# A change to a kernel

A Trainium2 kernel in Tile. Each change is traced through the code before it is run; then its result is given, and at the end why.

## The inputs

From the reference program:

~~~python
D_MODEL = 1024
BATCH = 1
SEQ = 256
DEPTH = 2
F32 = jnp.float32
CHUNK = 64
MIX_HALF = D_MODEL // 2
A_HEADS = 4
A_DK = MIX_HALF // A_HEADS
A_DV = MIX_HALF // A_HEADS
B_HEADS = 4
B_DK = MIX_HALF // (2 * B_HEADS)
B_DV = MIX_HALF // B_HEADS
GLA_LOWRANK = 16
GLA_GATE_NORMALIZER = 16.0
C_HEADS = 4
C_DK = MIX_HALF // (2 * C_HEADS)
C_DV = MIX_HALF // C_HEADS
ROPE_THETA = 10000.0
D_HEADS = 4
D_DK = MIX_HALF // D_HEADS
D_DV = MIX_HALF // D_HEADS
CONV_WIDTH = 3
N_EXPERTS = 16
N_GROUPS = 4
EXPERTS_PER_GROUP = N_EXPERTS // N_GROUPS
TOP_K = 2
D_EXPERT = D_MODEL
DISPATCH_BLOCK = 128
ALPHA = (2.0 * DEPTH) ** 0.25
BETA = (8.0 * DEPTH) ** -0.25
N_AB = (DEPTH + 1) // 2
N_CD = DEPTH // 2
LN_EPS = 1e-5
NORM_EPS = 1e-6
AB_SPLITS = (A_HEADS * A_DK, A_HEADS * A_DK, A_HEADS * A_DK, A_HEADS * A_DV, A_HEADS * A_DV,
             B_HEADS * B_DK, B_HEADS * B_DK, B_HEADS * B_DV, B_HEADS * B_DV, GLA_LOWRANK, GLA_LOWRANK)
AB_VALUE_COLS = (3, 7)
~~~

The reference program's inputs, by name, type and shape:

~~~text
x: float32 [1, 256, 1024]
ab_w_in: float32 [1, 1024, 4128]
ab_b_in: float32 [1, 4128]
hgrn_lb: float32 [3, 512]
gla_gk_up: float32 [1, 2, 16, 256]
gla_gk_b: float32 [1, 2, 256]
hgrn_norm: float32 [1, 512]
gla_norm: float32 [1, 512]
ab_w_out: float32 [1, 1024, 1024]
cd_w_in: float32 [1, 1024, 3600]
cd_b_in: float32 [1, 3600]
mlstm_conv_w: float32 [1, 3, 1024]
mlstm_conv_b: float32 [1, 1024]
mlstm_fgate_b: float32 [1, 2, 4]
ret_norm: float32 [1, 512]
mlstm_norm: float32 [1, 512]
cd_w_out: float32 [1, 1024, 1024]
ln_mix_g: float32 [2, 1024]
ln_mix_b: float32 [2, 1024]
ln_ffn_g: float32 [2, 1024]
ln_ffn_b: float32 [2, 1024]
router_w: float32 [1024, 16]
router_b: float32 [16]
moe_w1: float32 [2, 16, 1024, 1024]
moe_w3: float32 [2, 16, 1024, 1024]
moe_w2: float32 [2, 16, 1024, 1024]
~~~

## The kernel

This version passes the check below. Parts that the changes do not touch are left out, as marked.

~~~python
import math
from contextlib import ExitStack, nullcontext
import numpy as np
import concourse.bass as bass
import concourse.tile as tile
from concourse import mybir
from concourse._compat import with_exitstack
F32 = mybir.dt.float32
F32R = mybir.dt.float32r
BF = mybir.dt.bfloat16
I32 = mybir.dt.int32
AF = mybir.ActivationFunctionType
OP = mybir.AluOpType
AX = mybir.AxisListType.X
ENG = mybir.EngineType
D = 1024
T = 256
NE = 16
ALPHA = 4.0 ** 0.25
LN_EPS = 1e-5
NORM_EPS = 1e-6
NEG = -1e30
RING = 23
WORK = 8
SMALL = 25
WIDE = 8
FIRST = (4, 5)
PLACE = (0, 1, 15, 14, 2, 13, 3, 12, 4, 11, 5, 6, 7, 8, 9, 10)
def _tables():
    a = np.arange(128)
    row, col = a[:, None], a[None, :]
    same = (row // 64) == (col // 64)
# ... lines 33 to 72 left out
    for g, parts in groups.items():
        at = 0
        for n, v in parts.items():
            cols[n] = (g, at, v.shape[1])
            at += v.shape[1]
        arrays[g] = np.concatenate([np.asarray(v, f) for v in parts.values()], 1)
    i = np.arange(256)[None, None, :]
# ... lines 80 to 88 left out
_TAB, _COLS = _tables()
_EXTRA = {f"tab_{n}": v for n, v in _TAB.items()}
def _bcast(ap, n, off=0):
    return bass.AP(tensor=ap.tensor, offset=ap.offset + off, ap=[[0, 128], [1, n]])
@with_exitstack
def tile_trunk(ctx, tc, x, ab_w_in, ab_b_in, hgrn_lb, gla_gk_up, gla_gk_b, hgrn_norm, gla_norm, ab_w_out,
               cd_w_in, cd_b_in, conv_w, conv_b, fgate_b, ret_norm, mlstm_norm, cd_w_out,
               ln_mix_g, ln_mix_b, ln_ffn_g, ln_ffn_b, router_w, router_b, w1, w3, w2, tab_kept, tab_ab, tab_cd, dec, out, stage=99):
    nc = tc.nc
    V, S, G, PE = nc.vector, nc.scalar, nc.gpsimd, nc.tensor
    fx = ctx.enter_context(tc.tile_pool(name="fx", bufs=1))
    rg = ctx.enter_context(tc.tile_pool(name="rg", bufs=RING))
    wk = ctx.enter_context(tc.tile_pool(name="wk", bufs=WORK))
    sm = ctx.enter_context(tc.tile_pool(name="sm", bufs=SMALL))
    wd = ctx.enter_context(tc.tile_pool(name="wd", bufs=WIDE))
    pp = ctx.enter_context(tc.tile_pool(name="pp", bufs=8, space=bass.MemoryType.PSUM))
    cnt = [0]
    def nm(s):
        cnt[0] += 1
        return f"{s}_{cnt[0]}"
    live = []
    def ring(shape, dt=F32, name="r"):
        t = rg.tile([128] + shape, dt, tag="r", name=nm(name))
        live.append(t)
        assert len(live) <= RING, [x_.name for x_ in live]
        return t
    def free(*ts):
        for t in ts:
            n = [i for i, x_ in enumerate(live) if x_ is t]
            assert n, t.name
            live.pop(n[0])
    def work(shape, dt=F32, name="w"):
        return wk.tile(shape, dt, tag="w", name=nm(name))
    def small(shape, dt=F32, name="s"):
        return sm.tile(shape, dt, tag="s", name=nm(name))
    def wide(shape, dt=F32, name="s"):
        return wd.tile(shape, dt, tag="wd", name=nm(name))
    def bank(shape=(128, 512), name="ps"):
        return pp.tile(list(shape), F32, tag="ps", name=nm(name))
    def mm(o, l, r, start, stop):
        return PE.matmul(o, l, r, start=start, stop=stop, skip_group_check=True)
    def load_rows(src, r0, name="w"):
        t = ring([2, 1024], name=name)
        src = src[:, r0:r0 + 256].rearrange("o (k p) f -> p (o k) f", p=128) if len(src.shape) == 3 else \
            src[r0:r0 + 256].rearrange("(k p) f -> p k f", p=128)
        nc.sync.dma_start(t, src)
        return t
    tabs = {"kept": fx.tile([128, _TAB["kept"].shape[1]], F32, name="kept")}
    def c(n):
        g, o, w = _COLS[n]
        return tabs[g][:, o:o + w]
    def ones():
        return c("ones").to_broadcast([128, 128])
    def load_tab(g, src, dt):
        t = ring([_TAB[g].shape[1]], dt, name="tab")
        (nc.sync if dt == F32 else nc.gpsimd).dma_start(t, src)
        tabs[g] = t
    h = ring([2, 1024], name="h")
    nc.sync.dma_start(tabs["kept"], tab_kept)
    for t in range(2):
        nc.sync.dma_start(h[:, t, :], x[0, t * 128:(t + 1) * 128, :])
    ident = c("ident")
    swap = ident.rearrange("p (b c s) -> p c b s", b=2, c=2)
    eps = fx.tile([128, 2], F32, name="eps")
    G.memset(eps[:, 0:1], LN_EPS)
    G.memset(eps[:, 1:2], NORM_EPS)
    bsel = fx.tile([128, 8], F32R, name="bsel")
    V.tensor_copy(bsel, c("bsel"))
    brows = {}
    def bias_rows(src, n):
        brow = brows[0] = work([128, 512], F32R, name="brow")
        G.tensor_scalar(brow.rearrange("p (a b) -> p a b", a=4), ident[:, None, :].to_broadcast([128, 4, 128]), 0.0,
                        None, op0=OP.mult)
        b = work([8, 512], name="b8")
        nc.sync.dma_start(b[:n], src)
        def split_(after=None):
            with tc.issue_after(after.ins) if after else nullcontext():
                V.tensor_copy(brow[0:n], b[:n])
            V.tensor_tensor(brow[32:32 + n], b[:n], brow[0:n].bitcast(F32), op=OP.subtract)
            V.tensor_copy(brow[64:64 + n], brow[0:n])
            V.tensor_copy(brow[96:96 + n], brow[32:32 + n])
        return split_
    lnc = fx.tile([128, 64], F32, name="lnc")
    rows = work([128, 3, 128], name="rows")
    def load_bank_rows(i, srcs, q):
        at = 0
        for ap, k in srcs:
            q.dma_start(rows[at:at + k, i, :], ap)
            at += k
    def bank_cols(i, n):
        ps = bank()
        PE.transpose(ps[:, :n], rows[:n, i, :], ident[:n, :n])
        return ps[:, :n]
    def ln_load():
        load_bank_rows(1, [(a.rearrange("l (r q) -> (l r) q", q=128), 16)
                           for a in (ln_mix_g, ln_mix_b, ln_ffn_g, ln_ffn_b)], G)
    def ln_params():
        V.tensor_copy(lnc, bank_cols(1, 64))
    def ln_cols(ffn, l):
        g, b = 32 * ffn + 8 * l, 32 * ffn + 16 + 8 * l
        return lnc[:, g:g + 8], lnc[:, b:b + 8]
    def split(hi, lo, src, eng=None):
        S.activation(hi, src, AF.Copy)
        return (eng or V).tensor_tensor(lo, src, hi.bitcast(F32), op=OP.subtract)
    def transposed(src, hi, lo, t, blocks):
        ts = slice(t * 128, (t + 1) * 128)
        for b, cols in blocks:
            ps = bank()
            for k in range(4):
                PE.transpose(ps[:, k * 128:(k + 1) * 128], cols[:, k * 128:(k + 1) * 128], ident)
            last = split(hi[:, 4 * b:4 * b + 4, ts], lo[:, 4 * b:4 * b + 4, ts],
                         ps.rearrange("p (k t) -> p k t", k=4))
        return last
    def halves(t):
        return [(b, h[:, t, b * 512:(b + 1) * 512]) for b in range(2)]
    class Proj:
        def __init__(self, src, jobs, xh, xl, ahead, engines):
            self.src, self.jobs, self.xh, self.xl = src, jobs, xh, xl
            self.raw, self.pieces, self.ahead, self.engines = {}, {}, ahead, engines
            self.most, self.reserve = 4, 0
            self.loaded = self.conv = self.held = 0
            self.parts, self.order = [], []
            for j, job in enumerate(jobs):
                small_ = job[1] <= 64
                self.parts += [(j, 0, 8)] if small_ else [(j, 0, 4), (j, 4, 4)]
                self.order += [(j, 0, 8)] if small_ else [(j, k, 2) for k in range(0, 8, 2)]
        def load(self, most, reserve=0):
            while self.loaded < len(self.parts) and self.held < most and len(live) < RING - reserve:
                j, k0, n = self.parts[self.loaded]
                c0, w = self.jobs[j][:2]
                t = ring([n, w], name="wc")
                nc.sync.dma_start(t, self.src[k0 * 128:(k0 + n) * 128, c0:c0 + w].rearrange("(k p) f -> p k f", p=128))
                for k in range(n):
                    self.raw[j, k0 + k] = (t, k, k == n - 1)
                self.loaded += 1
                self.held += 1
        def convert(self, upto):
            while self.conv < min(upto, len(self.order)):
                j, k0, n = self.order[self.conv]
                if (j, k0) not in self.raw:
                    return
                w = self.jobs[j][1]
                pc = ring([2, n, w], F32R, name="pc")
                t, k, last = [self.raw.pop((j, k0 + i)) for i in range(n)][-1]
                src = t[:, k + 1 - n:k + 1, :]
                split(pc[:, 0], pc[:, 1], src, *self.engines(self.conv))
                self.pieces[j, k0] = pc
                self.conv += 1
# ... lines 237 to 240 left out
        def run(self):
            ps = None
            for i, (j, k0, n) in enumerate(self.order):
                c0, w, mode, done = self.jobs[j]
                if k0 == 0:
# ... lines 246 to 275 left out
    def drain(g):
        for _ in g:
            pass
    class Mix:
        def __init__(self):
            self.side, self.rate, self.acc = [], 0.0, 0.0
        def add(self, gen):
            self.side.append(gen)
        def soon(self, gen):
            self.side.insert(0, gen)
        def step(self):
            while self.side:
                try:
                    next(self.side[0])
                    return True
                except StopIteration:
                    self.side.pop(0)
            return False
        def run(self, main):
            for _ in main:
                self.acc += self.rate
                while self.acc >= 1.0:
                    self.acc -= 1.0
                    if not self.step():
                        self.acc = 0.0
        def finish(self):
            while self.step():
                pass
    def rsqrt(dst, src, scale, ecol, w):
        y = small([128, 16], name="rs_y")[:, :w]
        S.activation(y, src, AF.Ln, scale=scale, bias=eps[:, ecol:ecol + 1])
        S.activation(y, y, AF.Exp, scale=-0.5)
        v = small([128, 16], name="rs_v")[:, :w]
        V.tensor_scalar(v, src, scale, eps[:, ecol:ecol + 1], op0=OP.mult, op1=OP.add)
        u = small([128, 16], name="rs_u")[:, :w]
        V.tensor_tensor(u, y, y, op=OP.mult)
        V.tensor_tensor(u, u, v, op=OP.mult)
        V.tensor_scalar(u, u, -0.5, 1.5, op0=OP.mult, op1=OP.add)
        return V.tensor_tensor(dst, u, y, op=OP.mult)
    def moments(ys):
        st = small([128, 12], name="bst")
        for q in range(2):
            V.bn_stats(st[:, q * 6:q * 6 + 6], ys[q])
        mv = small([128, 2], name="bmv")
        V.bn_aggr(mv, st)
        return mv
    def normalise(ys, t):
        mv = moments(ys)
        rs, nm_ = small([128, 1], name="lrs"), small([128, 1], name="lnm")
        rsqrt(rs, mv[:, 1:2], 1.0, 0, 1)
        V.scalar_tensor_tensor(nm_, mv[:, 0:1], -1.0, rs, op0=OP.mult, op1=OP.mult)
        S.activation(h[:, t, 512:1024], ys[1], AF.Identity, bias=nm_, scale=rs)
        V.tensor_scalar(h[:, t, 0:512], ys[0], rs, nm_, op0=OP.mult, op1=OP.add)
# ... lines 329 to 337 left out
        def gained(t):
            for hf in range(2):
                with tc.issue_after(last.ins):
                    V.scalar_tensor_tensor(hs[t][hf], zs[t][hf], mv[:, t, 0:1], gb[hf][0], op0=OP.subtract, op1=OP.mult)
# ... lines 342 to 353 left out
    def ln_rows(ffn, l, tiles=None):
        gb = tiles or [[work([128, 512], name="lnb") for _ in range(2)] for _ in range(2)]
        for hf in range(2):
            for o, a in zip(gb[hf], ((ln_mix_g, ln_mix_b), (ln_ffn_g, ln_ffn_b))[ffn]):
                nc.sync.dma_start(o, _bcast(a, 512, l * 1024 + hf * 512))
        return gb
    def gain_bias(eng, t, gb, to=None):
        to = h if to is None else to
        for hf in range(2):
            cs = slice(hf * 512, hf * 512 + 512)
            eng.tensor_tensor(to[:, t, cs], h[:, t, cs], gb[hf][0], op=OP.mult)
            eng.tensor_tensor(to[:, t, cs], to[:, t, cs], gb[hf][1], op=OP.add)
    def preload_after(ins, tables="natural_log_exp_and_others"):
        with tc.issue_after(ins.ins):
            S.preload_act_table_set(tables)
    def head_scale(os_):
        ss = small([128, 2, 4], name="ss")
        for t in range(2):
            sq = work([128, 512], name="sq")
            S.activation(sq, os_[t], AF.Square)
            V.tensor_reduce(ss[:, t, :], sq.rearrange("p (h d) -> p h d", h=4), axis=AX, op=OP.add)
        r = small([128, 8], name="hr")
        rsqrt(r, ss.rearrange("p t h -> p (t h)"), 1.0 / 128, 1, 8)
        return r
    def head_apply(os_, r, gate):
        for t in range(2):
            for i in range(4):
                sl = slice(i * 128, (i + 1) * 128)
                V.scalar_tensor_tensor(gate(t)[:, sl], os_[t][:, sl], r[:, 4 * t + i:4 * t + i + 1], gate(t)[:, sl],
                                       op0=OP.mult, op1=OP.mult)
    def head_norm(os_, gate):
        head_apply(os_, head_scale(os_), gate)
    class OutProj:
        def __init__(self, w_t, ks):
            self.w, self.ks, self.pcs, self.ys = w_t, ks, {}, None
        def conv(self, i):
            k = self.ks[i]
            pc = ring([2, 1024], F32R, name="po")
            split(pc[:, 0], pc[:, 1], self.w[k // 2][:, k % 2, :], G if k % 2 else V)
            if k % 2:
                free(self.w[k // 2])
            self.pcs[i] = pc
        def mms(self, i, t, halves_=(0, 1)):
            k = self.ks[i]
            ts = slice(t * 128, t * 128 + 128)
            a, b = self.mh[:, k, ts], self.ml[:, k, ts]
            for hf in halves_:
                o, cs = self.ys[t][hf], slice(hf * 512, hf * 512 + 512)
                mm(o, a, self.pcs[i][:, 0, cs], i == 0, False)
                mm(o, a, self.pcs[i][:, 1, cs], False, False)
                mm(o, b, self.pcs[i][:, 0, cs], False, i == 7)
        def first(self):
            self.ys = [[bank(), bank()] for _ in range(2)]
            for i in range(4):
                for t in range(2):
                    self.mms(i, t)
                    yield
                free(self.pcs.pop(i))
                self.conv(i + 4)
        def second(self, t, hf):
            for i in range(4, 8):
                self.mms(i, t, (hf,))
    def mixer_ab(front, fill):
# ... lines 417 to 423 left out
        bcols = fx.tile([128, 8], F32, name="bcols")
# ... lines 425 to 432 left out
        def ev_f(d):
            def f(ps):
                for t in range(2):
                    z = work([128, 512], name="fz")
                    S.activation(z, ps[t], AF.Sigmoid)
                    V.tensor_tensor(z, z, olb, op=OP.mult)
                    V.tensor_tensor(fA[:, d, t, :], z, lbv, op=OP.add)
                    G.tensor_scalar(kA[:, d, t, :], fA[:, d, t, :], -1.0, 1.0, op0=OP.mult, op1=OP.add)
            return f
        def ev_qa(ps):
            for m in range(4):
                S.activation(qT[:, m, :], ps[m // 2][:, (m % 2) * 256:(m % 2) * 256 + 256], AF.Silu,
                             bias=bcols[:, m:m + 1])
        def ev_r(ps):
            S.activation(rT[0:32], ps[0][:32, :256], AF.Identity, bias=rbias)
            mix.soon(decays_b())
# ... lines 449 to 463 left out
        def ev_v(sl):
            def f(ps):
                for t in range(2):
                    S.activation(vAB[:, t, sl], ps[t], AF.Copy)
            return f
        def gate(ps, sl):
            for t in range(2):
                st["sig"] = S.activation(mixed[:, t, sl], ps[t], AF.Silu)
                G.tensor_tensor(mixed[:, t, sl], mixed[:, t, sl], gains[:, sl], op=OP.mult)
        def ev_ga(ps):
            gate(ps, slice(0, 512))
            pj.ahead, pj.most = 2, 2
            mix.add(scan_a())
            mix.add(setup_next())
            mix.rate = 1.3
        def ev_gb(ps):
            gate(ps, slice(512, 1024))
            preload_after(st["sig"])
            free(misc)
        def ev_qkb(ps):
            for m in range(2):
                V.tensor_scalar(qT[:, 4 + m, :], ps[0][:, m * 256:m * 256 + 256], bcols[:, 4 + m:5 + m], 0.125,
                                op0=OP.add, op1=OP.mult)
            for m in range(2):
                S.activation(kB[:, 1, m, :], ps[1][:, m * 256:m * 256 + 256], AF.Identity, bias=bcols[:, 6 + m:7 + m])
            mix.soon(turn_kb())
        def turn_kb():
            for _ in range(1):
                yield
            for t in range(2):
                pt = bank()
                for m in range(2):
                    PE.transpose(pt[:, m * 128:m * 128 + 128], kB[:, 1, m, t * 128:t * 128 + 128], ident)
                S.activation(kB[:, 0, t, :], pt[:, :256], AF.Copy)
        def ev_vb(ps):
            ev_v(slice(512, 1024))(ps)
            mix.add(scan_b())
# ... lines 501 to 511 left out
        def am(d):
            return c("af") if d == 0 else c("ab")
        def um(d):
            return c("uf") if d == 0 else c("ub")
        def mask(d, r):
            return c("mf" if d == 0 else "mb").bitcast(I32)[r, None, None, r].to_broadcast([64, 2, 2, 64])
        HALF = (slice(0, 64), slice(64, 128))
        CH = ((0, 1, 2), (3, 2, 1))
        def after(d, n):
            t, q = divmod(CH[d][n] + 1 - 2 * d, 2)
            return t, HALF[q]
        def scan_a():
# ... lines 524 to 538 left out
            U = {}
            def s0(d):
                for t in range(2):
                    ps = bank()
                    for n in range(2):
                        mm(ps, um(d), lfA[n][:, d, t, :], n == 0, n == 1)
                    e = work([128, 512], name="e4")
                    S.activation(e, ps, AF.Exp)
                    V.tensor_tensor(kst[:, d, t, :], kA[:, d, t, :], e, op=OP.mult)
# ... lines 548 to 637 left out
        def scan_b():
# ... lines 639 to 643 left out
            U = {}
            def s0(d):
                ps = bank((128, 2, 256))
                for t in range(2):
                    for n in range(2):
                        mm(ps[:, t], um(d), lfB[:, n, t, d * 256:d * 256 + 256], n == 0 and t == 0, n == 1)
                e = work([128, 2, 256], name="e4")
                S.activation(e, ps, AF.Exp, scale=1.0 / 16)
                V.tensor_tensor(kst[d], kB[:, 0], e, op=OP.mult)
# ... lines 653 to 763 left out
        def setup_next():
            moe_setup()
            ln_params()
            yield
            yield from fold_router()
            fc.setup()
            yield
        def engines(i):
            return (G if i % 4 == 3 else V,)
# ... lines 773 to 800 left out
    class Follow:
        def __init__(self, src, pj, fill, order):
            self.src, self.pj, self.fill, self.w = src, pj, fill, []
            self.order = order
            self.op = OutProj(self.w, [order[0] + i for i in range(4)] + [order[1] + i for i in range(4)])
        def load(self, reserve):
            if self.pj.loaded < len(self.pj.parts):
                return
            while len(self.w) < 4 and len(live) < RING - reserve:
                self.w.append(load_rows(self.src, len(self.w) * 256))
            if len(self.w) == 4:
                self.fill(reserve)
        def convert(self):
            for i in range(4):
                self.op.conv(i)
                yield
# ... lines 817 to 823 left out
        cs = [slice(128 * k, 128 * k + 512) for k in order]
# ... lines 825 to 846 left out
    CD_JOBS = [(2560, 512, "tok"), (3584, 16, "feat"), (1536, 512, "feat"), (2048, 512, "feat"), (0, 512, "tok"),
               (512, 512, "tok"), (3072, 512, "tok"), (1024, 512, "tok")]
    class FrontCD:
        def __init__(self):
            self.on = False
            self.cols, self.gcol = fx.tile([128, 40], F32, name="cdcols"), fx.tile([16, 1], F32, name="cdg")
            self.fgb = fx.tile([128, 2, 4], F32, name="fgb")
        def load(self):
            G.dma_start(self.gcol, cd_b_in[0, 3584:3600].rearrange("(p o) -> p o", o=1))
            G.dma_start(self.fgb, _bcast(fgate_b, 8).rearrange("p (d h) -> p d h", d=2))
            load_bank_rows(2, [(cd_b_in[0, 1536:2560].rearrange("(r q) -> r q", q=128), 8),
                               (conv_w[0].rearrange("w (r q) -> (w r) q", q=128), 24),
                               (conv_b[0].rearrange("(r q) -> r q", q=128), 8)], G)
        def setup(self):
            V.tensor_copy(self.cols, bank_cols(2, 40))
        def rows(self):
            bias_rows(cd_b_in[0, 0:3584].rearrange("(r q) -> r q", q=512), 7)()
        def params(self):
            self.on = True
            self.tab = t = ring([2048], name="cdt")
            n = _TAB["cd"].shape[1]
            nc.sync.dma_start(t[:, :n], tab_cd)
            tabs["cd"] = t
            self.gains = t[:, n:n + 1024]
            for i, a in enumerate((ret_norm, mlstm_norm)):
                nc.sync.dma_start(self.gains[:, i * 512:i * 512 + 512], _bcast(a, 512))
        def rest(self):
            pass
        def alloc(self):
            self.xh, self.xl = ring([8, 256], F32R, name="xh"), ring([8, 256], F32R, name="xl")
# ... lines 877 to 892 left out
    def mixer_cd(pj, fc, front, fill):
# ... lines 894 to 903 left out
        def ev_gates(ps):
            z = work([16, 256], name="gz")
            preload_after(S.activation(z, ps[0][:16, :256], AF.Identity, bias=fc.gcol))
            pt = bank()
            for t in range(2):
                PE.transpose(pt[:, t * 16:t * 16 + 16], z[:, t * 128:t * 128 + 128], ident[:16, :16])
            V.tensor_copy(gt_, pt[:, :32].rearrange("p (t e) -> p t e", t=2))
            mix.add(scan_gates())
            mix.rate = 1.0
# ... lines 913 to 931 left out
        def gate(ps, sl, fn):
            for t in range(2):
                st["sig"] = S.activation(mixed[:, t, sl], ps[t], fn)
                G.tensor_tensor(mixed[:, t, sl], mixed[:, t, sl], gains[:, sl], op=OP.mult)
        def ev_gc(ps):
            gate(ps, slice(0, 512), AF.Silu)
            preload_after(st["sig"])
        def ev_od(ps):
            gate(ps, slice(512, 1024), AF.Sigmoid)
            preload_after(st["sig"])
            st["od"] = True
            join_d()
        def ev_vd(ps):
            vd = ring([2, 4, 132], name="vd")
            st["vd"] = vd
            G.memset(vd[:, :, :, 128:129], 1.0)
            for t in range(2):
                S.activation(vd[:, t, :, 0:128], ps[t].rearrange("p (h d) -> p h d", h=4), AF.Copy)
# ... lines 950 to 964 left out
        def ev_vc(ps):
            vc = ring([2, 512], name="vc")
            st["vc"] = vc
            for t in range(2):
                S.activation(vc[:, t, :], ps[t], AF.Copy)
            mix.add(scan_c1())
            gb = ln_rows(1, 0)
            for t_ in range(2):
                gain_bias(G, t_, gb)
        def scan_gates():
# ... lines 975 to 991 left out
            F_ = fp[:, :16].rearrange("p (t d h) -> p t d h", t=2, d=2)
# ... lines 993 to 1009 left out
            M = []
# ... lines 1011 to 1028 left out
        def scan_d():
# ... lines 1030 to 1032 left out
            U = {}
            for _ in range(4):
                yield
            def s1(hd):
# ... lines 1037 to 1040 left out
                W = []
                for d in range(2):
# ... lines 1043 to 1049 left out
                    E_ = work([128, 3, 128], name="E_")
# ... lines 1051 to 1063 left out
            def s2(hd):
                W = U.pop(hd)
# ... lines 1066 to 1095 left out
        def join_d():
            if "hd" in st and "od" in st:
                hD, r = st["hd"]
                head_apply([hD[:, t, :] for t in range(2)], r, lambda t: mixed[:, t, 512:1024])
                free(hD)
        def scan_c1():
# ... lines 1102 to 1105 left out
            dect = ring([2, 4, 256], name="dect")
            nc.sync.dma_start(dect, dec.rearrange("p (t h i) -> p t h i", t=2, h=4))
            for t in range(2):
                ps = bank()
                for m in range(4):
                    PE.transpose(ps[:, m * 128:m * 128 + 128], qkc[:, t, m * 128:m * 128 + 128], ident)
                ts = slice(t * 128, t * 128 + 128)
                S.copy(qz[:, :, ts], ps[:, 0:256].rearrange("p (m i) -> p m i", m=2))
# ... lines 1114 to 1120 left out
            U = {}
            def s1(hd):
                sp = bank((128, 2, 256))
                for tj in range(2):
                    mm(sp[:, tj, :], kz[:, hd, tj * 128:tj * 128 + 128], qz[:, hd // 2, :], True, True)
                w = work([128, 2, 256], name="rw_")
                V.tensor_tensor(w, sp, dect[:, :, hd, :], op=OP.mult)
                U[hd] = w
            def s2(hd):
                hs = slice(hd * 128, hd * 128 + 128)
                for ti in range(2):
                    for tj in range(2):
                        mm(oc[ti][:, hs], U[hd][:, tj, ti * 128:ti * 128 + 128], st["vc"][:, tj, hs],
                           hd == 0 and tj == 0, tj == 1)
            for i in range(5):
                if i < 4:
# ... lines 1137 to 1150 left out
    rw = fx.tile([128, 2, 8, 16], F32, name="rw")
    raw = {}
    rsum = fx.tile([128, 2, 16], F32, name="rsum")
    rc = fx.tile([128, 2, 16], F32, name="rc")
    rb = fx.tile([128, 16], F32, name="rb")
    tri = fx.tile([128, 128], BF, name="tri")
    zg = fx.tile([128, 2, 192], F32, name="zg")
    po = fx.tile([128, 2, 32], F32, name="po")
    flat = fx.tile([128, 2], BF, name="flat")
    qg = fx.tile([128, 2, 2, NE], F32, name="qg")
    turn = fx.tile([1, 2, NE], I32, name="turn")
    most = turn[:, 1, 0:1]
    def moe_load():
        raw[0] = work([128, 8, 16], name="rw0")
        G.dma_start(raw[0], router_w.rearrange("(k p) e -> p k e", p=128))
        G.dma_start(rb, _bcast(router_b, 16))
    def moe_setup():
        G.tensor_copy(tri, c("lt").bitcast(F32))
        G.memset(flat[:, 0:1], 0.0)
        G.memset(flat[:, 1:2], 1.0)
    def fold_router():
        ps = bank()
        for l in range(2):
            V.tensor_tensor(rw[:, l], raw[0], ln_cols(0, l)[0][:, :, None].to_broadcast([128, 8, 16]), op=OP.mult)
        part = work([128, 2, 16], name="rws")
        V.tensor_reduce(part, rw.rearrange("p l k e -> p l e k"), axis=AX, op=OP.add)
        for k in range(8):
            mm(ps[:16, 0:2], raw[0][:, k, :], lnc[:, 16 + k:32:8], k == 0, k == 7)
        col = small([16, 2], name="rcc")
        V.tensor_copy(col, ps[:16, 0:2])
        yield
        ps = bank()
        mm(ps[:, 32:64], ones(), part.rearrange("p l e -> p (l e)"), True, True)
        V.tensor_copy(rsum, ps[:, 32:64].rearrange("p (l e) -> p l e", l=2))
        for l in range(2):
            mm(ps[:, 16 * l:16 * l + 16], col[:, l:l + 1].to_broadcast([16, 128]), ident[:16, :16], False, True)
        V.tensor_copy(rc, ps[:, :32].rearrange("p (l e) -> p l e", l=2))
    EC = (ENG.PE, ENG.Activation, ENG.DVE)
    EP = EC + (ENG.Pool,)
    LARGE = [PLACE.index(r) for r in range(7)]
    class FrontMoE:
        def __init__(self, l, ex):
            self.l, self.ex = l, ex
        def alloc(self):
            self.hT = ring([8, 256], name="hT")
            self.acc = ring([2, 1024], name="acc")
            self.lg = None
        def half(self, t, hf):
            return h[:, t, hf * 512:hf * 512 + 512]
        def part(self, t, hf):
            if not (t or hf):
                self.st = [small([128, 12], name="bst") for _ in range(2)]
                self.mv = small([128, 2, 2], name="bmv")
            V.bn_stats(self.st[t][:, hf * 6:hf * 6 + 6], self.half(t, hf))
            if hf:
                V.bn_aggr(self.mv[:, t, :], self.st[t])
        def turn(self, t, q):
            ts = slice(t * 128, (t + 1) * 128)
            if self.lg is None:
                self.lg = bank()
            ps, z = bank(), self.half(t, q)
            for k in range(4):
                PE.transpose(ps[:, k * 128:(k + 1) * 128], z[:, k * 128:(k + 1) * 128], ident)
            S.copy(self.hT[:, 4 * q:4 * q + 4, ts], ps.rearrange("p (k t) -> p k t", k=4))
            for k in range(4):
                kk = 4 * q + k
                self.last = mm(self.lg[:, t * 16:t * 16 + 16], self.hT[:, kk, ts], rw[:, self.l, kk, :],
                               t == kk == 0, kk == 7)
        def end(self):
            self.turn(0, 1)
            self.rs, self.nm = small([128, 2], name="lrs"), small([128, 2], name="lnm")
            rsqrt(self.rs, self.mv[:, :, 1], 1.0, 0, 2)
            V.scalar_tensor_tensor(self.nm, self.mv[:, :, 0], -1.0, self.rs, op0=OP.mult, op1=OP.mult)
            self.lgs = wide([128, 2, 16], name="lgs")
            for t in range(2):
# ... lines 1226 to 1232 left out
        def norm(self, after):
            self.rows = gb = [[work([128, 512], name="lnb") for _ in range(2)] for _ in range(2)]
            for i in range(4):
                ps = bank()
                with tc.issue_after(self.last.ins):
                    mm(ps, ident[:, i:i + 1].to_broadcast([128, 128]), self.gb, True, True)
                with tc.issue_after(after.ins):
                    S.activation(gb[i % 2][i // 2], ps, AF.Copy, scale=ALPHA)
            G.tensor_scalar(h[:, 0], h[:, 0], self.rs[:, 0:1], self.nm[:, 0:1], op0=OP.mult, op1=OP.add)
            with tc.issue_after(after.ins):
                S.activation(h[:, 1], h[:, 1], AF.Identity, bias=self.nm[:, 1:2], scale=self.rs[:, 1:2])
        def lift(self, after):
            for t in range(2):
                with tc.issue_after(after.ins):
                    gain_bias(V, t, self.rows, self.acc)
        def gains(self):
            self.gb = work([128, 512], name="gb")
            G.memset(self.gb, 0.0)
            for i, a in enumerate((ln_mix_g, ln_mix_b)):
                nc.sync.dma_start(self.gb[2 * i:2 * i + 2], a[self.l].rearrange("(r q) -> r q", q=512))
    def route(fr):
        def sm_(shape, name, dt=F32):
            return (wide if shape == [16] else small)([128, 2] + shape, dt, name=name)
        lg = fr.lgs
        m, r = sm_([1], "r_m"), sm_([1], "r_r")
        V.tensor_reduce(m, lg, axis=AX, op=OP.max, negate=True)
# ... lines 1259 to 1274 left out
        before = c("before").rearrange("p (i j) -> p i j", i=4)[:, None].to_broadcast([128, 10, 4, 4])
# ... lines 1276 to 1278 left out
        V.tensor_tensor(gt, xj, xi, op=OP.is_gt)
        V.tensor_tensor(eq, xj, xi, op=OP.is_equal)
        V.tensor_tensor(eq, eq, before, op=OP.mult)
        V.tensor_tensor(eq, eq, gt, op=OP.add)
        V.tensor_reduce(rk, eq, axis=AX, op=OP.add)
# ... lines 1284 to 1306 left out
        V.tensor_tensor(g, sc, r.to_broadcast([128, 2, 16]), op=OP.mult)
        V.tensor_tensor(g, g, oh, op=OP.mult)
        V.tensor_reduce(m, g, axis=AX, op=OP.add)
        V.reciprocal(m, m)
        V.tensor_tensor(g, g, m.to_broadcast([128, 2, 16]), op=OP.mult)
# ... lines 1312 to 1318 left out
        V.tensor_reduce(rank, g3, axis=AX, op=OP.add)
# ... lines 1320 to 1333 left out
    def moe(l, fr, nxt):
# ... lines 1335 to 1342 left out
        def of(i):
            return [(q, g)[z][:, :, first:first + 1] if not i else qg[:, z, :, i:i + 1] for z in range(2)]
        def gather(grp, at=0, last=4, after=None):
            n = last - at
            if grp not in xgs:
                xgs[grp] = ring([8, 256], name="xg")
            xg = xgs[grp][:, :, at * 64:last * 64]
            pg = work([128, 2, n, 64], name="pg")
            for t in range(2):
                V.tensor_tensor(pg[:, t], c("iota")[:, None, :].to_broadcast([128, n, 64]),
                                (qg[:, 0, t, grp * 4 + at:grp * 4 + last] if grp + at else of(0)[0][:, t])[:, :, None]
                                .to_broadcast([128, n, 64]),
                                op=OP.is_equal)
            for b, w in ((0, 2), (2, 2), (4, 4)) if n == 1 else ((0, 2), (2, 2), (4, 2), (6, 2)):
                ps = bank()[:, :w * n * 64].rearrange("p (k s) -> p k s", k=w)
                for kk in range(w):
                    for t in range(2):
                        with tc.issue_after(after.ins) if after else nullcontext():
                            mm(ps[:, kk, :], h[:, t, (b + kk) * 128:(b + kk + 1) * 128],
                               pg[:, t].rearrange("p e s -> p (e s)"), kk == 0 and t == 0, t == 1)
                if w > 2:
                    o = xg[:, b:b + w]
                    V.tensor_tensor(o, ps, lng[:, b:b + w, None].to_broadcast([128, w, 64]), op=OP.mult)
                    moved[0] = V.tensor_tensor(o, o, lnb[:, b:b + w, None].to_broadcast([128, w, 64]), op=OP.add)
                for kk in range(w if w == 2 else 0):
                    k = b + kk
                    if kk:
                        S.activation(xg[:, k, :], ps[:, kk, :], AF.Identity, bias=lnb[:, k:k + 1], scale=lng[:, k:k + 1])
                    else:
                        moved[0] = V.tensor_scalar(xg[:, k, :], ps[:, kk, :], lng[:, k:k + 1], lnb[:, k:k + 1],
                                                   op0=OP.mult, op1=OP.add)
                after = (yield) or after
        def add(t, oc, ps):
            hs = acc[:, t, oc * 512:oc * 512 + 512]
            V.tensor_tensor(hs, hs, ps, op=OP.add)
        def slots(e, b):
            qv = small([128, 2], name="qb")
            V.tensor_scalar(qv, of(e)[0][:, :, 0], -64.0 - 32 * b, None, op0=OP.add)
            return qv
        def picked(e, b, to=po):
            qv = slots(e, b)
            for t in range(2):
                V.tensor_scalar(to[:, t, :], c("iota")[:, 0:32], qv[:, t:t + 1], None, op0=OP.is_equal)
        def rare_in(ps, xo, po=po):
            ps = ps[:, 0:256].rearrange("p (k s) -> p k s", k=8)
            for k in range(8):
                for t in range(2):
                    mm(ps[:, k, :], h[:, t, k * 128:(k + 1) * 128], po[:, t, :], k == 0 and t == 0, t == 1)
            V.tensor_tensor(xo, ps, lng[:, :, None].to_broadcast([128, 8, 32]), op=OP.mult)
            V.tensor_tensor(xo, xo, lnb[:, :, None].to_broadcast([128, 8, 32]), op=OP.add)
        def rare_up(ps, xo, a, si, piece):
            for k in range(8):
                for p in range(2):
                    for cc in range(2):
                        o = 64 * p + 32 * cc
                        mm(ps[o:o + 32, :], xo[:, k, :], piece(p, k, cc), k == 0, k == 7)
            S.activation(si[64:128], ps[0:64], AF.Silu)
            V.tensor_tensor(a[0:64], ps[64:128], si[64:128], op=OP.mult)
        def rare_down(e, b, banks, a, tiles, into, piece):
            y, si, ov = tiles
            ba, bb = banks
            ht = ov[:, 256:512].rearrange("p (j s) -> p j s", j=4)
            zo = si[:, 0:320].rearrange("p (t s) -> p t s", t=2)
            for j in range(4):
                PE.transpose(bb[:, j * 64:j * 64 + 64], a[0:64, j * 128:j * 128 + 128], ident[0:64, 0:64])
            S.copy(ht, bb[:, 0:256].rearrange("p (j s) -> p j s", j=4))
            V.memset(zo, 0.0)
            qv = slots(e, b)
            for t in range(2):
                V.tensor_scalar(zo[:, t].rearrange("p (b s) -> p b s", b=5)[:, 0::2, :],
                                c("iota")[:, None, 0:32].to_broadcast([128, 3, 32]),
                                qv[:, t:t + 1], of(e)[1][:, t], op0=OP.is_equal, op1=OP.mult)
            for oc in range(2):
                for t in range(2):
                    PE.transpose(ba[:, (oc * 2 + t) * 128:(oc * 2 + t + 1) * 128], zo[:, t, 32 * oc:32 * oc + 128], ident)
            V.tensor_copy(si, ba)
            for j in range(4):
                for gp in range(4):
                    kk, oc = gp // 2 * 4 + j, gp % 2
                    mm(bb[32 * gp:32 * gp + 32, :], ht[:, j, gp // 2 * 32:gp // 2 * 32 + 32], piece(2, kk, oc),
                       j == 0, j == 3)
            S.copy(y, bb)
            for t in range(2):
                for oc in range(2):
                    g_ = si[:, (2 * oc + t) * 128:(2 * oc + t + 1) * 128]
                    if into is not None:
                        mm(into[t][oc], g_, y, False, False)
                        continue
                    ps = (ba, bb)[oc]
                    mm(ps, g_, y, True, True)
                    add(t, oc, ps)
        def large(banks, tiles):
            ov, bufs = tiles[2], (tiles[3], tiles[0], tiles[1])
            xo = ov[:, 0:256].rearrange("p (k s) -> p k s", k=8)
            of_ = ov[:, 256:320].rearrange("p (t s) -> p t s", t=2)
            def block(e, n, at, b):
                def piece(p, k, cc):
                    to = bufs[cc] if p < 2 else bufs[0]
                    src = (w1, w3, w2)[p][l, at, k * 128:k * 128 + 128, cc * 512:cc * 512 + 512]
                    G.dma_start(to, src.rearrange("o p f -> p (o f)"))
                    return to
                with tc.If(n > 64 + 32 * b):
                    picked(e, b, of_)
                    rare_in(banks[0], xo, of_)
                    rare_up(banks[1], xo, tiles[0], tiles[1], piece)
                    rare_down(e, b, banks, tiles[0], tiles[:3], None, piece)
                    if b < 5:
                        block(e, n, at, b + 1)
            with tc.If(nc.values_load(most[0:1, 0:1], engines=EP, min_val=0, max_val=256) > 95):
                for e in LARGE:
                    n = nc.values_load(turn[0:1, 0, e:e + 1], engines=EP, min_val=0, max_val=256)
                    if e < len(FIRST):
                        at = slice(FIRST[e], FIRST[e] + 1)
                    else:
                        at = bass.ds(nc.values_load(turn[0:1, 1, e:e + 1], engines=(ENG.Pool,), min_val=0,
                                                    max_val=NE - 1), 1)
                    block(e, n, at, 1)
        drain(gather(0, 0, 1))
        ex.fill(0)
        yb = ys = zs = pair = None
        for i in range(NE):
# ... lines 1464 to 1467 left out
            v = nc.values_load(n_, engines=EC, min_val=0, max_val=256)
            vp = nc.values_load(n_, engines=(ENG.PE,), min_val=0, max_val=256)
            si, act, ht, ov = (work([128, 512], name=n_) for n_ in ("si", "act", "ht", "ov"))
            if not i:
                fr.lift(moved[0])
            if i == 8:
                large([bank(), bank()], [act, si, ov, ht])
            picked(i, 0)
            def piece(p, k, cc):
                return (w1s, w3s, w2s)[p][k // 2][:, k % 2, cc * 512:cc * 512 + 512]
            def up(ps, gate, sl, b, start):
                for k in (2 * b, 2 * b + 1):
                    for o, ws in ((gate, w1s), (64 - gate, w3s)):
                        for cc in range(2):
                            m = mm(ps[o + 32 * cc:o + 32 * cc + 32, :], xg[:, k, sl],
                                   ws[b][:, k % 2, cc * 512:cc * 512 + 512], start and k == 0, k == 7)
                return m
            ha, hb, hc = bank(), bank(), [bank(), bank()]
# ... lines 1486 to 1501 left out
            S.activation(si[0:64], hb[64:128], AF.Silu)
            V.tensor_tensor(act[0:64], ha[64:128], si[64:128], op=OP.mult)
            V.tensor_tensor(act[64:128], hb[0:64], si[0:64], op=OP.mult)
            cols = [slice(0, 256), slice(256, 512)]
            for t in range(2):
# ... lines 1507 to 1511 left out
            if not i:
                drain(gather(0, 1, 4, last))
            if i % 4 == 3 and i < NE - 1:
                free(xgs[i // 4])
                drain(gather(i // 4 + 1))
# ... lines 1517 to 1523 left out
            if odd:
                pt = bank()
                for oc in range(2):
                    for t in range(2):
                        PE.transpose(pt[:, (oc * 2 + t) * 128:(oc * 2 + t + 1) * 128],
                                     zg[:, t, 64 * oc:64 * oc + 128], ident)
                gt = work([128, 512], name="gt")
                last = S.copy(gt, pt)
            if i == NE - 1:
                zs = [[bank(), bank()] for _ in range(2)]
                for t in range(2):
                    for oc in range(2):
                        mm(zs[t][oc], ident, acc[:, t, oc * 512:oc * 512 + 512], True, False)
            for cs in cols:
                pt = bank()
                for j in range(2):
                    PE.transpose(pt[:, j * 128:j * 128 + 128], act[:, cs][:, j * 128:j * 128 + 128], swap)
                S.copy(ht[:, cs], pt[:, 0:256])
            hv = ht.rearrange("p (j c s) -> p j c s", j=4, c=2)
            w2s = ex.get(i, 2)
            pb = [bank(), bank()]
            with tc.If(v > 64):
                rare_down(i, 0, pb, ov, [act, si, ov], zs, piece)
            if not odd:
                yb = [bank(), bank()]
                ys = [work([128, 512], name="y") for _ in range(2)]
            for kk in range(8):
                cc, j = divmod(kk, 4)
                for oc in range(2):
                    r = slice(64 * (oc ^ odd), 64 * (oc ^ odd) + 64)
                    last = mm(yb[oc][r, :], hv[:, j, cc, :], w2s[kk // 2][:, kk % 2, oc * 512:oc * 512 + 512], kk == 0, kk == 7)
                if kk % 2:
                    free(w2s[kk // 2])
# ... lines 1557 to 1560 left out
            if i == NE - 1:
                free(xgs[i // 4])
            if i == 8 and nxt is not None:
                nxt.rows()
            if i == NE - 1 and nxt is None:
                lr = ring([4, 512], name="lnb")
                gb = ln_rows(1, l, [[lr[:, 0], lr[:, 1]], [lr[:, 2], lr[:, 3]]])
# ... lines 1568 to 1589 left out
    class Experts:
        def __init__(self, l, after=None):
            self.l, self.n, self.tiles, self.after, self.known = l, 0, {}, after, False
        def fill(self, reserve):
            while len(live) < RING - reserve and self.n < 12 * NE:
                t, i = divmod(self.n, 12)
                if t >= len(FIRST):
                    if not self.known:
                        return
                    if not i:
                        r_ = nc.values_load(turn[0:1, 1, t:t + 1], engines=(ENG.SP,), min_val=0, max_val=NE - 1)
                        self.at = bass.ds(r_, 1)
                else:
                    self.at = slice(FIRST[t], FIRST[t] + 1)
                p, r = (i % 2, i // 2) if i < 8 else (2, i - 8)
                self.tiles.setdefault((t, p), []).append(load_rows((w1, w3, w2)[p][self.l, self.at], r * 256))
# ... lines 1606 to 1608 left out
        def get(self, t, p):
            ts = self.tiles.pop((t, p))
            assert len(ts) == 4
            return ts
    def engines(i):
        return (G if i % 4 == 3 or i < 2 else V,)
    pj = Proj(cd_w_in[0], CD_JOBS, None, None, 3, engines)
    fc = None if stage == 2 else FrontCD()
    def early(reserve):
        pj.load(2, reserve + 1)
        if pj.loaded == 2 and not fc.on:
            fc.params()
        pj.load(7, reserve + 1)
# ... lines 1622 to 1667 left out
_INS = ["x", "ab_w_in", "ab_b_in", "hgrn_lb", "gla_gk_up", "gla_gk_b", "hgrn_norm", "gla_norm", "ab_w_out",
        "cd_w_in", "cd_b_in", "mlstm_conv_w", "mlstm_conv_b", "mlstm_fgate_b", "ret_norm", "mlstm_norm", "cd_w_out",
        "ln_mix_g", "ln_mix_b", "ln_ffn_g", "ln_ffn_b", "router_w", "router_b", "moe_w1", "moe_w3", "moe_w2"]
def kernel(**inputs):
# ... lines 1672 to 1676 left out
    for name, a in given:
        arrays[f"in_{name}_dram"] = a
        args.append(nc.dram_tensor(f"in_{name}_dram", a.shape, mybir.dt.from_np(a.dtype), kind="ExternalInput").ap())
    args.append(nc.dram_tensor("out_0_dram", (1, T, D), F32, kind="ExternalOutput").ap())
# ... lines 1681 to 1685 left out
~~~

## The check

Each version is built for the chip and then run in the instruction-level simulator with its race detector on. The run must end, and the outputs must be finite and agree with the reference within bounds. A version can fail by a data race, a semaphore race, a deadlock, NaN or inf, wrong values, a read of memory that it has not written, or a refusal by the build. The simulator fills memory that was never written with NaN and refuses most reads of bytes that still belong to an earlier tile. Tile gives a tile its slot at its first write; tiles of one tag take their slots in the order in which the code first writes them, while other ready work may be reordered; a deadlock over slots is found when the kernel is built. The race detector takes semaphore waits and drains, with what follows from them, as order. Queue order serves between TensorE's matmuls and transposes, except in the row-tile case below; on another engine it does not order a compute instruction's write after an earlier compute instruction's read, whatever the distance. It also counts as data races, when nothing orders them, two engines on one PSUM bank and 32-partition quadrant, reads included; two matmuls from different row tiles of one tiling mode into one bank and quadrant; and two Pool instructions in which different Q7 cores both read or both write the same 16 partitions, the cores being counted from each operand's start partition. A wait on an engine's compute instruction covers its earlier compute instructions. Most reads of SBUF or PSUM bytes last written under another tensor's name are refused, padding included.

## Change 1, to the kernel above

~~~diff
--- before.py
+++ after.py
@@ -127,10 +127,16 @@
         return pp.tile(list(shape), F32, tag="ps", name=nm(name))
     def mm(o, l, r, start, stop):
         return PE.matmul(o, l, r, start=start, stop=stop, skip_group_check=True)
+    def paired(z, k):
+        o = 256 * (k // 2) + k % 2
+        return z[:, o:o + 255:2]
     def load_rows(src, r0, name="w"):
         t = ring([2, 1024], name=name)
-        src = src[:, r0:r0 + 256].rearrange("o (k p) f -> p (o k) f", p=128) if len(src.shape) == 3 else \
+        src = src[:, r0:r0 + 256].rearrange("o (p k) f -> p (o k f)", k=2) if len(src.shape) == 3 else \
             src[r0:r0 + 256].rearrange("(k p) f -> p k f", p=128)
+        if len(src.shape) == 2:
+            nc.sync.dma_start(t.rearrange("p k f -> p (k f)"), src)
+            return t
         nc.sync.dma_start(t, src)
         return t
     tabs = {"kept": fx.tile([128, _TAB["kept"].shape[1]], F32, name="kept")}
@@ -180,10 +186,20 @@
         PE.transpose(ps[:, :n], rows[:n, i, :], ident[:n, :n])
         return ps[:, :n]
     def ln_load():
-        load_bank_rows(1, [(a.rearrange("l (r q) -> (l r) q", q=128), 16)
-                           for a in (ln_mix_g, ln_mix_b, ln_ffn_g, ln_ffn_b)], G)
+        for i, a in enumerate((ln_mix_g, ln_mix_b)):
+            G.dma_start(rows[8 * i:8 * i + 8, 1:3, :].rearrange("r a q -> r (a q)"),
+                        a.rearrange("l (b q) -> (l b) q", q=256))
+        for i, a in enumerate((ln_ffn_g, ln_ffn_b)):
+            G.dma_start(rows[32 + 16 * i:48 + 16 * i, 1, :], a.rearrange("l (r q) -> (l r) q", q=128))
     def ln_params():
-        V.tensor_copy(lnc, bank_cols(1, 64))
+        ps = bank()
+        two = rows[0:16, 1:3, :].rearrange("r a q -> r (a q)")
+        for k in range(2):
+            PE.transpose(ps[:, 16 * k:16 * k + 16], paired(two, k), ident[:16, :16])
+        PE.transpose(ps[:, 32:64], rows[32:64, 1, :], ident[32:64, 32:64])
+        V.tensor_copy(lnc[:, 0:32].rearrange("p (a k) -> p k a", k=2),
+                      ps[:, 0:32].rearrange("p (k a) -> p k a", k=2))
+        V.tensor_copy(lnc[:, 32:64], ps[:, 32:64])
     def ln_cols(ffn, l):
         g, b = 32 * ffn + 8 * l, 32 * ffn + 16 + 8 * l
         return lnc[:, g:g + 8], lnc[:, b:b + 8]
@@ -1162,7 +1178,7 @@
     most = turn[:, 1, 0:1]
     def moe_load():
         raw[0] = work([128, 8, 16], name="rw0")
-        G.dma_start(raw[0], router_w.rearrange("(k p) e -> p k e", p=128))
+        G.dma_start(raw[0].rearrange("p (b k) e -> p b k e", k=2), router_w.rearrange("(b p k) e -> p b k e", p=128, k=2))
         G.dma_start(rb, _bcast(router_b, 16))
     def moe_setup():
         G.tensor_copy(tri, c("lt").bitcast(F32))
@@ -1210,7 +1226,7 @@
                 self.lg = bank()
             ps, z = bank(), self.half(t, q)
             for k in range(4):
-                PE.transpose(ps[:, k * 128:(k + 1) * 128], z[:, k * 128:(k + 1) * 128], ident)
+                PE.transpose(ps[:, k * 128:(k + 1) * 128], paired(z, k), ident)
             S.copy(self.hT[:, 4 * q:4 * q + 4, ts], ps.rearrange("p (k t) -> p k t", k=4))
             for k in range(4):
                 kk = 4 * q + k
@@ -1358,7 +1374,7 @@
                 for kk in range(w):
                     for t in range(2):
                         with tc.issue_after(after.ins) if after else nullcontext():
-                            mm(ps[:, kk, :], h[:, t, (b + kk) * 128:(b + kk + 1) * 128],
+                            mm(ps[:, kk, :], paired(h[:, t], b + kk),
                                pg[:, t].rearrange("p e s -> p (e s)"), kk == 0 and t == 0, t == 1)
                 if w > 2:
                     o = xg[:, b:b + w]
@@ -1387,7 +1403,7 @@
             ps = ps[:, 0:256].rearrange("p (k s) -> p k s", k=8)
             for k in range(8):
                 for t in range(2):
-                    mm(ps[:, k, :], h[:, t, k * 128:(k + 1) * 128], po[:, t, :], k == 0 and t == 0, t == 1)
+                    mm(ps[:, k, :], paired(h[:, t], k), po[:, t, :], k == 0 and t == 0, t == 1)
             V.tensor_tensor(xo, ps, lng[:, :, None].to_broadcast([128, 8, 32]), op=OP.mult)
             V.tensor_tensor(xo, xo, lnb[:, :, None].to_broadcast([128, 8, 32]), op=OP.add)
         def rare_up(ps, xo, a, si, piece):
@@ -1404,7 +1420,7 @@
             ht = ov[:, 256:512].rearrange("p (j s) -> p j s", j=4)
             zo = si[:, 0:320].rearrange("p (t s) -> p t s", t=2)
             for j in range(4):
-                PE.transpose(bb[:, j * 64:j * 64 + 64], a[0:64, j * 128:j * 128 + 128], ident[0:64, 0:64])
+                PE.transpose(bb[:, j * 64:j * 64 + 64], paired(a[0:64], j), ident[0:64, 0:64])
             S.copy(ht, bb[:, 0:256].rearrange("p (j s) -> p j s", j=4))
             V.memset(zo, 0.0)
             qv = slots(e, b)
@@ -1438,7 +1454,7 @@
             def block(e, n, at, b):
                 def piece(p, k, cc):
                     to = bufs[cc] if p < 2 else bufs[0]
-                    src = (w1, w3, w2)[p][l, at, k * 128:k * 128 + 128, cc * 512:cc * 512 + 512]
+                    src = (w1, w3, w2)[p][l, at, 256 * (k // 2) + k % 2:256 * (k // 2) + 256:2, cc * 512:cc * 512 + 512]
                     G.dma_start(to, src.rearrange("o p f -> p (o f)"))
                     return to
                 with tc.If(n > 64 + 32 * b):
@@ -1537,7 +1553,7 @@
             for cs in cols:
                 pt = bank()
                 for j in range(2):
-                    PE.transpose(pt[:, j * 128:j * 128 + 128], act[:, cs][:, j * 128:j * 128 + 128], swap)
+                    PE.transpose(pt[:, j * 128:j * 128 + 128], paired(act[:, cs], j), swap)
                 S.copy(ht[:, cs], pt[:, 0:256])
             hv = ht.rearrange("p (j c s) -> p j c s", j=4, c=2)
             w2s = ex.get(i, 2)
~~~

### Trace

1. The hunks in order.
 - `paired(z, k)`: new view, columns `o:o+255:2` with `o = 256*(k//2) + k%2`.
 - `load_rows`: a 3-D source becomes `p (o k f)`, tag "r", tile [2,1024]; a 2-D source stays `(k p)`.
 - `ln_load`: mix gains and biases go to `rows[0:16, 1:3]`, ffn ones to `rows[32:64, 1]`.
 - `ln_params`: three transposes into one `bank()`, then two copies to `lnc`.
 - `moe_load`: `raw[0]` takes rows of `router_w` in (b p k) order.
 - `turn`, `gather`, `rare_in`: stationary slices of `h` become `paired`.
 - `rare_down`: `a[0:64]` is read paired.
 - `piece` in `large`: the DRAM rows step by 2.
 - The `swap` transposes read `paired(act[:, cs], j)`.

2. `paired` bounds. For k = 0 the slice is 0:255:2, which is 0..254, 128 elements. For k = 1 it is 1:256:2, 128 elements up to 255. For k = 7 on a 1024-wide row, o = 769 and the stop is 1024, again 128. On a 512-wide half, k = 3 gives 257:512:2. On 256 columns, j = 1 gives 1:256:2. Every use stays within its operand, and the step is along the free dimension.

3. `load_rows`. The second `if` tests `len(src.shape) == 2` after `src` was reassigned. Does it select the wrong branch? An expert slice [1,256,1024] is rearranged to [128,2048], rank 2, and takes the flattened DMA. An output-projection source is rearranged to rank 3 and goes to `nc.sync.dma_start(t, src)`. Both shapes match their destination. In `(o k f)`, o has size 1 while k and f are contiguous (steps 1024 and 1). Partition p, k now holds row r0 + 2p + k.

4. Matching contraction order for w1 and w3. `ws[b][:, k%2, ...]` with k = 2b + s holds row 256b + 2p + s. `gather` makes `xg[:, k]` from `paired(h[:, t], k)`, feature 256(k//2) + 2p + k%2. For k = 5 both give 513 + 2p. `rare_in` uses the same view, and the `large` slice `256*(k//2) + k%2 : 256*(k//2)+256 : 2` has 128 rows, the same ones.

5. w2. For `cs` 256:512, j = 1, cc = 1, the transpose yields feature 512 + 256 + 2p + 1. `kk = 4 + 3 = 7` reads `w2s[3][:, 1]`, row 768 + 2p + 1. These are equal. `rare_down` with j = 3 gives `a` column 257 + 2p within its 512-wide half, and `piece(2, kk, oc)` with kk = 3 or 7 holds the corresponding row. `swap` permutes tokens only, so it is indifferent to the feature order.

6. Router. `raw[0][p, 2b+k]` holds row 256b + 2p + k. `turn` puts feature 512q + 256(k//2) + 2p + k%2 at `hT[:, 4q+k]`, and `rw[:, l, kk]` holds the same index. This needs `lnc[:, 8l+kk]` in the same order. The fp32 stationary operands with step 2 are ordinary access patterns.

7. Index algebra of `ln_params`. `two[a, 2p+k]` with a = 8i + 4l + b goes to `ps[p, 16k+a]`, and the first copy places it at `lnc[2a+k]` = 16i + 8l + 2b + k. `ln_cols(0, l)` reads from 8l and 16+8l, so the intended order is right. The ffn columns 32:64 keep their former positions. The unwritten `rows[16:32, 1]` is not read any more.

8. PE side of `ln_params`. The lines are
 `PE.transpose(ps[:, 16 * k:16 * k + 16], paired(two, k), ident[:16, :16])` for k = 0, 1, and
 `PE.transpose(ps[:, 32:64], rows[32:64, 1, :], ident[32:64, 32:64])`.
 The first two contract over partitions 0..15, so they sit in row tile 0 of the 32-row mode. The third has both operands at partitions 32..63: K = 32, row tile 32 of the same mode. All three have 128 output partitions, so their column extent is the same. The base offset 32 is legal, and the identity's block there is a true identity.

9. Does anything order transpose 2 against transpose 3? All write one `ps` tile, one 2 KiB bank, on all four quadrants. The columns differ (0:32 against 32:64), but the collision rule goes by bank and quadrant. The Trainium skill's page "PSUM — Partial Sum Buffer" states that two TensorE writes from different row tiles of one tiling mode into one bank and quadrant raise the collision error. The framework adds only queue order between two TensorE instructions that write one tile, and the check excludes queue order across row tiles. Between the second and third transposes stands no PE wait on a PE instruction: the third's waits concern the DMAs into `rows` and the earlier users of the bank. The copies that read `ps` come after all three. The pair is unordered. The old form, `rows[:64, 1, :]`, was one instruction and had no such pair.

10. Comparison with a near neighbour: the unchanged `fold_router` writes one bank with a K = 128 matmul (`ones()`) and K = 16 matmuls starting at partition 0. Those are of different tiling modes, and the small ones share row tile 0. It does not have the shape of step 9.

11. Writers of `rows[.., 2, ..]`. `ln_load` now writes `rows[0:16, 1:3]`, hence index 2 on partitions 0..15. `FrontCD.load` calls `load_bank_rows(2, ...)` with 8 + 24 + 8 rows, hence `rows[0:40, 2]`. Partitions 0..15 at index 2 belong to both. `ln_params` reads them as the second half of each 256-wide mix row; `bank_cols(2, 40)` in `fc.setup` reads them as the cd bias and convolution rows. The places where `ln_load` and `fc.load` are called are left out. In `setup_next`, `ln_params()` comes before `fc.setup()`. If both loads are traced before `ln_params`, the later load destroys the other's data: either the mix gains take cd biases, or the cd biases take gains. Only an `fc.load` placed between the two reads would avoid it. The writes are ordered by dependency tracking, so this would show as finite wrong values, after the step 9 event.

12. Weighing. The expert, router and down-projection reorderings agree index by index. Two faults remain. The unordered pair of transposes from row tiles 0 and 32 into one bank is fixed by printed lines alone, and the detector would meet it while `ln_params` runs. The overlap at `rows[0:16, 2]` depends on unseen call sites and would only show in the output comparison. The forecast is a data race on the PSUM bank of `ln_params`, with wrong values as the second candidate.

Verdict before the run: it fails with a data race (chance of passing: 4 in 100).

### Result

The version failed with a data race.

~~~text
PsumBankConflict: PSUM bank conflict (core 0): PE WRITE(ps_162_1179) and the earlier PE WRITE(ps_162_1179) both use PSUM bank 7, partitions 0-31, and nothing orders them: the earlier instruction is PE instruction #630 and engine PE is only synchronized with PE instructions through #598. PSUM collision: two Tensor Engine matmuls from different row tiles (stationary operands at SBUF partitions 0 and 32, tiling mode 32x128) write the same PSUM bank quadrant (partitions 0-127 and 0-127) without ordering. The PE array runs different row tiles of one tiling mode concurrently; on trn2 this is NRT error 1004 (PSUM_COLLISION) at 4 or more fp32 columns per matmul and silently wrong sums at 1-2 columns.
Prior Instruction I-1181 :  PE Matmult out=[dt.float32@ps_162_1179_set+16:[[512, 128], [1, 16]]] in=[dt.float32@kept_73_set:[[249, 16], [1, 16]], dt.float32@rows_2_84_set+129:[[384, 16], [2, 128]]] start_tensor_calc=True stop_tensor_calc=True is_transpose=True tile_size=(32, 128) tile_position=(0, 0)  update:S[PE_49]+=9
Current Instruction I-1182 :  PE Matmult wait:S[DMASW5_49]>=16 out=[dt.float32@ps_162_1179_set+32:[[512, 128], [1, 32]]] in=[dt.float32@kept_73_set+8000:[[249, 32], [1, 32]], dt.float32@rows_2_84_set+12416:[[384, 32], [1, 128]]] start_tensor_calc=True stop_tensor_calc=True is_transpose=True tile_size=(32, 128) tile_position=(32, 0)  update:S[PE_49]++1
~~~

## Trying a fix

Step 9 found this fault: PE WRITE I-1181 (ps_162_1179+16, tile_position (0, 0)) and I-1182 (+32, tile_position (32, 0)) share bank 7. The ffn transpose needs its own PSUM tile. Step 11's overlap at rows[0:16, 2] needs partitions that FrontCD.load never writes.

~~~diff
--- before.py
+++ after.py
@@ -188,5 +188,5 @@
     def ln_load():
         for i, a in enumerate((ln_mix_g, ln_mix_b)):
-            G.dma_start(rows[8 * i:8 * i + 8, 1:3, :].rearrange("r a q -> r (a q)"),
+            G.dma_start(rows[64 + 8 * i:72 + 8 * i, 1:3, :].rearrange("r a q -> r (a q)"),
                         a.rearrange("l (b q) -> (l b) q", q=256))
         for i, a in enumerate((ln_ffn_g, ln_ffn_b)):
@@ -194,11 +194,12 @@
     def ln_params():
         ps = bank()
-        two = rows[0:16, 1:3, :].rearrange("r a q -> r (a q)")
+        two = rows[64:80, 1:3, :].rearrange("r a q -> r (a q)")
         for k in range(2):
-            PE.transpose(ps[:, 16 * k:16 * k + 16], paired(two, k), ident[:16, :16])
-        PE.transpose(ps[:, 32:64], rows[32:64, 1, :], ident[32:64, 32:64])
+            PE.transpose(ps[:, 16 * k:16 * k + 16], paired(two, k), ident[64:80, 64:80])
         V.tensor_copy(lnc[:, 0:32].rearrange("p (a k) -> p k a", k=2),
                       ps[:, 0:32].rearrange("p (k a) -> p k a", k=2))
-        V.tensor_copy(lnc[:, 32:64], ps[:, 32:64])
+        ps = bank()
+        PE.transpose(ps[:, 0:32], rows[32:64, 1, :], ident[32:64, 32:64])
+        V.tensor_copy(lnc[:, 32:64], ps[:, 0:32])
     def ln_cols(ffn, l):
         g, b = 32 * ffn + 8 * l, 32 * ffn + 16 + 8 * l
~~~

The mix transposes share row tile 64 and one bank; the ffn transpose, from row tile 32, writes another tile. If that tile takes the same slot, it waits for the first copy. Rows 64:80 at indices 1 and 2 stay clear of the cd rows 0:40 and ffn rows 32:64. One more PSUM tile is first written, with little deadlock risk since both are evacuated at once. Unseen users of the mix columns of lnc remain the main doubt. Chance of passing: 84 in 100.

The patched version passed the check.

The run confirms that with two PSUM tiles in `ln_params` the check finds no race and the values agree; the patched version was not run on a chip. The patch cures the collision and gives up nothing of the change; a same-slot reuse only waits for the first copy. The move to partitions 64 to 79 also removes step 11's overlap, but no run tested that hunk alone.

## Why change 1 failed

The deciding rule is in the Trainium skill's page "PSUM — Partial Sum Buffer" and in the message: TensorE writes from different row tiles of one tiling mode must not go to one bank and quadrant at the same time. Before the change the old `bank_cols(1, 64)` was a single transpose into its bank, so there was no pair to order.

A chip can be harmed too: the skill page measured error 1004 at 4 or more fp32 columns, and these writes have 16 and 32.

The trace in hindsight. The forecast was right. Step 9 decided it, with step 8 supplying the row tiles 0 and 32. One remark in step 5 is false: `swap` does not permute tokens only. The partitions of `act` hold a 32-slot block, the 512-column half `cc` and the slot, and `swap` also brings the `cc` halves together, as the `c` of `hv` shows. The order of the features inside a half is untouched, so the index match of step 5 stands.

Step 11 rested on left-out call sites of `ln_load` and `fc.load`. The overlap of `rows[0:16, 2]` with the 8 + 24 + 8 = 40 rows of `load_bank_rows(2, ...)` is real in the printed lines, but its wrong values were never seen in a run. The patched version does not have it. That version also keeps the reordering that steps 4 to 7 traced, and its pass supports that reordering within the check's bounds, where the run executes it.

To carry over. When one transpose or matmul is split into several that fill the same PSUM bank, compare the start partitions of their SBUF operands: those from different row tiles of one tiling mode that write the same 32-partition quadrant of it need separate banks, or a real wait or an explicit drain between them, even with disjoint columns.
